# A change to a kernel

A Trainium2 kernel in raw Bass. Each change is traced through the code before it is run; then its result is given, and at the end why.

## The inputs

From the reference program:

~~~python
D_MODEL = 2048
BATCH = 1
SEQ = 256
DEPTH = 1
D_MIX = D_MODEL
D_CONF = D_MIX // 2
D_SC = D_MIX - D_CONF
CONF_KERNEL = 31
SC_KERNEL = 3
D_IN_PROJ = 2 * D_CONF + 3 * D_SC
PEER_HEADS = 8
N_KEYS = 128
N_EXPERTS = N_KEYS * N_KEYS
D_KEY = 256
D_HALF = D_KEY // 2
TOPK_HALF = 16
TOPK = 16
TOKEN_BLOCK = 128
LN_EPS = 1e-5
DEEPNORM_ALPHA = (2.0 * DEPTH) ** 0.25
DEEPNORM_BETA = (8.0 * DEPTH) ** -0.25
kernel_name = 'hybrid_conformer_shortconv_peer_layer'
_drawn_inputs = setup_inputs
def setup_inputs(seed: int = 0) -> dict:
    key = jax.random.key(seed)
    ks = jax.random.split(key, 20)
    f32 = jnp.float32
    L = DEPTH
    def nrm(k, shape, scale):
        return jax.random.normal(k, shape, f32) * scale
    return {
        'x': jax.random.normal(ks[0], (BATCH, SEQ, D_MODEL), f32),
        'w_in': nrm(ks[1], (L, D_MODEL, D_IN_PROJ), D_MODEL ** -0.5),
        'b_in': nrm(ks[2], (L, D_IN_PROJ), 0.02),
        'conf_conv_w': nrm(ks[3], (L, CONF_KERNEL, D_CONF), CONF_KERNEL ** -0.5),
        'conf_conv_b': nrm(ks[4], (L, D_CONF), 0.02),
        'conf_ln_g': 1.0 + nrm(ks[5], (L, D_CONF), 0.02),
        'conf_ln_b': nrm(ks[6], (L, D_CONF), 0.02),
        'sc_conv_w': nrm(ks[7], (L, SC_KERNEL, D_SC), SC_KERNEL ** -0.5),
        'sc_conv_b': nrm(ks[8], (L, D_SC), 0.02),
        'w_out': nrm(ks[9], (L, D_MIX, D_MODEL), D_MIX ** -0.5 * DEEPNORM_BETA),
        'b_out': nrm(ks[10], (L, D_MODEL), 0.02),
        'ln1_g': 1.0 + nrm(ks[11], (L, D_MODEL), 0.02),
        'ln1_b': nrm(ks[12], (L, D_MODEL), 0.02),
        'w_q': nrm(ks[13], (L, D_MODEL, PEER_HEADS * D_KEY), D_MODEL ** -0.5),
        'sub_keys': nrm(ks[14], (L, PEER_HEADS, 2, N_KEYS, D_HALF), D_HALF ** -0.5),
        'peer_u': nrm(ks[15], (L, N_EXPERTS, D_MODEL), D_MODEL ** -0.5),
        'peer_v': nrm(ks[16], (L, N_EXPERTS, D_MODEL), DEEPNORM_BETA),
        'ln2_g': 1.0 + nrm(ks[17], (L, D_MODEL), 0.02),
        'ln2_b': nrm(ks[18], (L, D_MODEL), 0.02),
    }
def setup_inputs(seed=0):
    import zlib
    import numpy as np
    out = dict(_drawn_inputs(seed))
    spreads = {}
    factors = {'conf_ln_g': 2.901, 'conf_ln_b': 3.508, 'sc_conv_b': 2.734, 'ln2_g': 2.826, 'ln2_b': 2.842}
    for name, (base, spread) in spreads.items():
        noise = np.random.default_rng([zlib.crc32(name.encode()), seed]).standard_normal(out[name].shape)
        drawn = base * np.exp(spread * noise) if base else spread * noise
        out[name] = __import__('jax').numpy.asarray(drawn.astype(out[name].dtype))
    for name, factor in factors.items():
        out[name] = (out[name] * factor).astype(out[name].dtype)
    return out
~~~

## The kernel

This version passes the check below. Parts that the changes do not touch are left out, as marked.

~~~python
import concourse.bass as bass
from concourse import mybir
from contextlib import ExitStack
P = 128
T = 256
TB = T // P
D = 2048
KT = D // P
HALF = KT // 2
CONF_TILES = 8
SC_TILES = 8
TAPS = 31
SC_TAPS = 3
HEADS = 8
TOPK = 16
N_KEYS = 128
DCH = 512
NCH = D // DCH
GROUP = 4
GROUPS = N_KEYS // GROUP
BATCH = 8
INNER = 2
OUTER = BATCH // INNER
JOINED = 2
JCOLS = JOINED * DCH
NB = T // BATCH
PICKS = HEADS * TOPK
ROWS = 5
PICKS_IN = 8
# ... lines 30 to 35 stand in the diff
FRACTION = 0x007FFFFF
ONE = 0x3F800000
ALPHA = 2.0 ** 0.25
# ... lines 39 to 47 left out
U_UP = U_Q + 2 * 2 * HEADS
U_DOWN = U_UP + 2 * N_KEYS
U_END = U_DOWN + 2 * NCH * GROUPS
EXP_AT = 5
SEL_AT = 14
U_ROUTED = U_UP + 36
# ... lines 54 to 60 stand in the diff
U_LAST = U_DOWN + 2 * NCH * G_LAST
def gate_tile(m):
    return GATE0 + GATE_STEP * m
def gated_tokens(c):
    return BATCH * len([m for m in range(NB) if gate_tile(m) <= c])
# ... lines 66 to 69 left out
        return U_DOWN + 2 * NCH * g + 2 * ORDER.index(j)
    return U_LAST + 2 * LAST * ORDER.index(j) + 2 * (g - G_LAST)
# ... lines 72 to 82 stand in the diff
def raw_slot(u):
    return (u - U_DEEP) % RING if isinstance(u, int) and u >= U_DEEP else u % RAW
def raw_loads(u):
    before = U_DEEP // RAW if raw_slot(u) < RAW else 0
# ... lines 87 to 93 left out
V_UNITS = 2 * JOINED * GROUPS
COPY0, COPY1 = 24, U_DOWN - 8
def pick_unit(k):
    return U_DOWN + 18 + (U_LAST - U_DOWN - 6) * k // PICKS
def acts_issued(k):
    return min(PICKS, 2 * PICKS_IN + (3 * max(0, k - ROWS + 1) + 1) // 2)
# ... lines 100 to 107 left out
def build(nc, x_t, x_nat, w_in, w_out, w_q, u_w, v_w, params, sub_keys, b_out, ln1_g, ln1_b, ln2_g, ln2_b, out):
# ... lines 109 to 116 left out
    ds = bass.ds
    ctx = ExitStack()
    with ctx:
        def sb(name, shape, dt, where=ctx):
            return where.enter_context(nc.sbuf_tensor(name, shape, dt))
        def sem(name):
            return ctx.enter_context(nc.semaphore(name))
# ... lines 124 to 126 left out
        stats = sb("stats", [P, TB, NCH, 6], f32)
        mv = sb("mv", [P, TB, 2], f32)
        rstd = sb("rstd", [P, TB, 1], f32)
        neg_mean = sb("neg_mean", [P, TB, 1], f32)
        def coefs(name, where):
# ... lines 132 to 138 stand in the diff
        tab1 = sb("tab1", [P, T], f16)
        tab2 = sb("tab2", [P, T], f16)
        gate_p = sb("gate_p", [P, T], bf16)
        gate_t = sb("gate_t", [P, PARTS, T], f16)
        oh1 = sb("oh1", [P, OUTER, N_KEYS, INNER], bf16)
        gtmp = sb("gtmp", [P, N_KEYS, BATCH], f32)
        oh2g = sb("oh2g", [P, OUTER, PARTS, N_KEYS, INNER], f16)
        down1 = ExitStack()
        c_sets += [coefs("c1", down1)]
# ... lines 148 to 169 left out
        keys = sb("keys", [P, 2 * HEADS * N_KEYS], f32, early)
# ... lines 171 to 173 left out
        route = ExitStack()
        sb("route_pad", [P, 24, T], f32, route)
        s_all = sb("s_all", [P, 2 * HEADS, T], f32, route)
        q_t = [sb(f"q_t{i}", [P, T], f32, route) for i in range(2)]
        srest = sb("srest", [P, TB, N_KEYS], f32, route)
        cand = sb("cand", [P, TB, TOPK, TOPK], f32, route)
        crest = sb("crest", [P, TB, TOPK * TOPK], f32, route)
        hv = [sb(f"hv{i}", [P, TB, TOPK], f32, route) for i in range(2)]
        hidx = sb("hidx", [P, TB, 2 * HEADS, TOPK], u32, route)
        hidx_f = sb("hidx_f", [P, TB, 2 * HEADS, TOPK], f32, route)
        tv = sb("tv", [P, TB, HEADS, TOPK], f32, route)
        tci = sb("tci", [P, TB, HEADS, TOPK], u32, route)
        tab_f = sb("tab_f", [P, 2, TB, HEADS, TOPK], f32, route)
        sel = sb("sel", [P, 3, TB, HEADS, TOPK], f32, route)
        ssum = sb("ssum", [P, TB, HEADS], f32, route)
        gate = sb("gate", [P, T], f32, route)
        gate_e = sb("gate_e", [P, T], u32, route)
# ... lines 191 to 196 stand in the diff
        acc = sb("acc", [P, TB, D], f32, x1_place)
        x1_place.close()
        down2 = ExitStack()
        res = sb("res", [P, TB, D], f32, down2)
# ... lines 201 to 209 left out
        def parts_of(u):
            if isinstance(u, int) and u >= U_END - SPLIT:
                return tail_hi[u % SPLIT], tail_lo[u % SPLIT]
# ... lines 213 to 223 stand in the diff
        bank = [psum[:, i, :] for i in range(8)]
        gate_psum = psum[:, 2:6, :].rearrange("p k c -> p (k c)")\
            .rearrange("p (t w e) -> p w e t", t=BATCH, w=PARTS, e=N_KEYS)
# ... lines 227 to 229 left out
        tab_u = bank[7].bitcast(u32).rearrange("p (w b h k) -> p w b h k", w=2, b=TB, h=HEADS)
        differ = psum[:, 2:6, :].rearrange("p k c -> p (k c)").rearrange("p (a s) -> p a s", a=TOPK)
        numbers = bank[6][:, TOPK * TOPK:TOPK * TOPK + PICKS]
        def gate_part(w, e0, e1):
            return gate_psum[:, w, e0:e1, :]
        def tile_pair(c):
            return hid[:, c, :]
        y_banks = [[bank[6], bank[7]], [bank[4], bank[5]], [bank[1], bank[3]], [bank[0], bank[2]]]
        def x1_bank(b, d):
            return y_banks[d][b]
        def v_bank(j, b):
# ... lines 241 to 247 stand in the diff
        lo_done = [sem(f"lo_done{i}") for i in range(SPLIT)]
        used = sem("used")
# ... lines 250 to 308 left out
        g_folded = sem("g_folded")
        chi_done = sem("chi_done")
        clo_done = sem("clo_done")
        ln2_in = sem("ln2_in")
        ln2_rstd = sem("ln2_rstd")
        neg_done = sem("neg_done")
        normed = sem("normed")
        pool_ln = sem("pool_ln")
# ... lines 317 to 330 stand in the diff
        out_done = sem("out_done")
        block = ctx.enter_context(nc.Block())
# ... lines 333 to 342 left out
        def _(sp):
            def load(u, src):
                if u >= RAW:
                    before = raw_before(u)
                    if before is None:
                        sp.wait_ge(used, USED0 + U_DOWN)
                    else:
                        wait_lo(sp, before, before)
                sp.dma_start(raw_of(u), src).then_inc(raw_in[raw_slot(u)], 16)
            def load_x(c):
                sp.dma_start(xt_raw[:, 4 * c:4 * c + 4, :], x_t[:, 4 * c:4 * c + 4, :]).then_inc(xt_in[c], 16)
# ... lines 354 to 368 left out
            def stream(src, base, first, end):
                for n in range(first, end):
# ... lines 371 to 375 left out
            sp.dma_start(acc[:, :, :], x_nat.rearrange("(b p) d -> p b d", p=P)).then_inc(xn_in, 16)
            stream(w_in, 0, 4 * RAW, 7 * RAW)
            sp.dma_start(bo[:, :], b_out.to_broadcast([P, D])).then_inc(bo_in, 16)
            stream(w_in, 0, 7 * RAW, 10 * RAW)
            sp.dma_start(keys[:, :], sub_keys).then_inc(keys_in, 16)
            stream(w_in, 0, 10 * RAW, U_OUT)
            stream(w_out, U_OUT, 0, U_Q - U_OUT)
            for dst, src in ((ln_g, ln1_g), (ln_b, ln1_b)):
                sp.dma_start(dst, src.to_broadcast([P, D])).then_inc(ln1_in, 16)
            for n, half_unit in enumerate((0, 2, 1, 3)):
# ... lines 386 to 389 left out
            sp.wait_ge(x1_done, TB * NCH)
            sp.dma_start(x1_dram.rearrange("b p d -> p b d"), acc[:, :, :]).then_inc(x1_out, 16)
            stream(w_q, U_Q, 2 * RAW, U_UP - U_Q)
            stream(u_w, U_UP, 0, U_DOWN - U_UP)
# ... lines 394 to 400 stand in the diff
                    sp.wait_ge(clo_done, 9)
                    for dst, src in ((ln2g, ln2_g), (ln2b, ln2_b)):
                        sp.dma_start(dst[:, :], src.to_broadcast([P, D])).then_inc(ln2_in, 16)
                load(U_DOWN + n, v_w[2 * NCH * g + 2 * j + h])
            for n, (b, d) in enumerate(LN2_VECTOR):
                sp.wait_ge(fin, n + 1)
                sp.dma_start(out[b * P:(b + 1) * P, d * DCH:(d + 1) * DCH],
                             res[:, b, d * DCH:(d + 1) * DCH]).then_inc(out_done, 16)
            sp.wait_ge(out_done, 16 * NCH * TB)
        @block.gpsimd
        def _(pool):
# ... lines 412 to 420 left out
            nc.gpsimd.iota(sp_tok[:, :], [[1, 1]], base=0, channel_multiplier=1,
# ... lines 422 to 425 left out
            def stream_rest(first, end):
                assert first % RAW == 0 and end % RAW == 0
                with pool.Fori(first // RAW, end // RAW) as i:
# ... lines 429 to 435 left out
            def gather_rows(k):
                if k >= ROWS:
                    pool.wait_ge(picked_done, k - ROWS + 1)
# ... lines 439 to 457 stand in the diff
                gather_acts(acts_issued(k - 1), acts_issued(k))
            pool.wait_ge(ln2_in, 32)
            for n, (b, d) in enumerate(LN2_POOL):
                sl = slice(d * DCH, (d + 1) * DCH)
                pool.wait_ge(normed, 2 * n + 2)
                nc.gpsimd.tensor_tensor(res[:, b, sl], res[:, b, sl], ln2g[:, sl], ALU.mult).then_inc(pool_ln, 1)
                pool.wait_ge(pool_ln, n + 1)
                nc.gpsimd.tensor_tensor(res[:, b, sl], res[:, b, sl], ln2b[:, sl], ALU.add).then_inc(fin_pool, 1)
        @block.scalar
        def _(act):
            def hi(u, slot_u):
                if isinstance(u, int) and u >= U_DEEP:
                    act.wait_ge(raw_in[raw_slot(u)], 16 * raw_loads(u))
                else:
# ... lines 472 to 478 stand in the diff
            def x_hi(c):
                act.wait_ge(xt_in[c], 16)
# ... lines 481 to 492 left out
            with act.Fori(0, CONF_TILES // 2) as i:
                for b in range(2):
# ... lines 495 to 498 left out
                    act.wait_ge(used, USED0 + u + 4)
# ... lines 500 to 505 left out
            with act.Fori(0, SC_TILES // 4) as i:
                for b in range(4):
# ... lines 508 to 511 left out
                    act.wait_ge(used, USED0 + u + 6)
# ... lines 513 to 555 left out
            for t in range(2 * HEADS):
# ... lines 557 to 560 left out
                act.wait_ge(used, USED0 + (u + 2 if t else u + 3))
# ... lines 562 to 565 left out
            def gelu(c):
                n = gated_tokens(c)
                act.wait_ge(used, USED0 + U_UP + 2 * c + 2)
# ... lines 569 to 571 left out
                if n < T:
                    parts.append((hid[:, c, n:T], n, T))
# ... lines 574 to 577 left out
                for dst, t0, t1 in parts:
                    i = nc.scalar.activation(dst, bank[c % 2][:, t0:t1], ACT.Gelu)
# ... lines 580 to 589 stand in the diff
                nc.scalar.activation(hid[:, e:N_KEYS, BATCH * m:BATCH * (m + 1)], gate_part(0, e, N_KEYS), ACT.Copy)\
                    .then_inc(g_copied, 1)
                if m:
                    act.wait_ge(g_folded, m)
                nc.scalar.activation(gtmp[:, 0:e, :], gate_part(0, 0, e), ACT.Copy).then_inc(g_copied, 1)
            def coef_hi(g):
                act.wait_ge(g_folded, NB)
                if GROUP * (g + 1) > GATE0:
                    act.wait_ge(hid_done, GROUP * (g + 1) - GATE0)
                if g == 1:
                    act.wait_ge(used, USED0 + U_DOWN)
                elif 2 <= g <= G_LAST:
# ... lines 602 to 608 stand in the diff
                    act.wait_ge(g_done, NB)
                nc.scalar.activation(hi_c[:, :, :], hid[:, mine, :], ACT.Copy).then_inc(chi_done, 1)
            for c in range(N_KEYS):
                u = U_UP + 2 * c
                hi(u + HLEAD, u + HLEAD)
                if c == 0:
                    scores_out(2 * HEADS - 1)
                if c == EXP_AT:
                    act.wait_ge(rt_exp_in, 1)
                    nc.scalar.activation(sel[:, 2], sel[:, 2], ACT.Exp).then_inc(rt_exp, 1)
# ... lines 619 to 622 left out
                for m in range(NB):
# ... lines 624 to 627 left out
                if c in DUMP_TILES:
                    dump(DUMP_TILES.index(c))
                if c == COEF0_AT:
                    coef_hi(0)
            for u in range(U_DOWN, U_END):
                if u + HLEAD < U_END:
                    hi(u + HLEAD, u + HLEAD)
                if u in coef_at:
                    coef_hi(coef_at[u])
# ... lines 637 to 643 stand in the diff
                act.wait_ge(neg_done, turn + 1)
                mine = [d for block, d in LN2_POOL if block == b]
                for d in mine:
                    nc.scalar.activation(res[:, b, d * DCH:(d + 1) * DCH], x2_place(b, d),
                                         ACT.Identity, bias=neg_mean[:, b, :]).then_inc(normed, 1)
                    n_normed += 1
                    act.wait_ge(ln2_rstd, turn + 1)
                    act.wait_ge(normed, n_normed)
                    nc.scalar.activation(res[:, b, d * DCH:(d + 1) * DCH], res[:, b, d * DCH:(d + 1) * DCH],
                                         ACT.Copy, scale=rstd[:, b, :]).then_inc(normed, 1)
                    n_normed += 1
            for n, (b, d) in enumerate(LN2_POOL):
                act.wait_ge(fin_pool, n + 1)
                act.dma_start(out[b * P:(b + 1) * P, d * DCH:(d + 1) * DCH],
                              res[:, b, d * DCH:(d + 1) * DCH]).then_inc(out_done, 16)
        @block.vector
        def _(dve):
            tt = nc.vector.tensor_tensor
            ts = nc.vector.tensor_scalar
            stt = nc.vector.scalar_tensor_tensor
            def lo(u, slot_u):
                if vector_takes(slot_u):
                    dve.wait_ge(hi_done, u + 1)
                    hi_w, lo_w = parts_of(slot_u)
                    tt(lo_w[:, :], raw_of(slot_u), hi_w[:, :].bitcast(f32),
# ... lines 669 to 673 left out
            for n, (credit, count) in enumerate(credits):
                nc.vector.memset(stats[:, 0, 0, n:n + 1], 0.0).then_inc(credit, count)
# ... lines 676 to 707 left out
            def x2_in(b, d):
# ... lines 709 to 713 left out
            def chunk_stats(b, d, added, x_in):
                dve.wait_ge(ln_chain, added)
                return link(nc.vector.bn_stats(stats[:, b, d, :], x_in(b, d)))
            def moments(b):
                dve.wait_ge(ln_chain, chain[0])
                dve.wait_ge(ln_chain, link(nc.vector.bn_aggr(mv[:, b, :],
                                                             stats[:, b, :, :].rearrange("p c s -> p (c s)"))))
                nc.vector.tensor_scalar_add(mv[:, b, 1:2], mv[:, b, 1:2], EPS).then_inc(ln_var, 1)
            def inverse(b, count):
                dve.wait_ge(ln_std, count)
                return link(nc.vector.reciprocal(rstd[:, b, :], rstd[:, b, :]))
# ... lines 725 to 727 left out
            def scale(b, d, b_, needs, done, x_in, x_out):
                dve.wait_ge(ln_chain, needs)
                stt(columns(x_out, b, d), x_in(b, d), rstd[:, b, :], b_[:, d * DCH:(d + 1) * DCH],
                    ALU.mult, ALU.add).then_inc(done, 1)
# ... lines 732 to 738 left out
            with dve.Fori(0, CONF_TILES // 2) as i:
                for b in range(2):
# ... lines 741 to 743 left out
                    stt(apad[:, ds(t, 1), TAPS - 1:TAPS - 1 + T].rearrange("p a t -> p (a t)"), bank[b][:, 0:T],
                        prm[:, ds(PC_B + 2 * t, 1)], sig[:, b, :], ALU.add, ALU.mult).then_inc(glu_done, 1)
# ... lines 746 to 752 left out
            for b in range(TB):
                stt(acc[:, b, :], acc[:, b, :], ALPHA, bo[:, :], ALU.mult, ALU.add).then_inc(xres_done, 1)
# ... lines 755 to 794 left out
            tt(cacc[:, 0, :, :], cacc[:, 0, :, :], cacc[:, 1, :, :], ALU.add).then_inc(cconv_done, 1)
            dve.wait_ge(cconv_done, 1)
            def sum_tiles(src, done):
                n = CONF_TILES // 2
                tt(cacc[:, 1, 0:n, :], cacc[:, src, 0:n, :], cacc[:, src, n:2 * n, :], ALU.add).then_inc(done, 1)
                for k in range(1, 3):
                    n //= 2
                    dve.wait_ge(done, k)
                    tt(cacc[:, 1, 0:n, :], cacc[:, 1, 0:n, :], cacc[:, 1, n:2 * n, :], ALU.add).then_inc(done, 1)
# ... lines 804 to 817 left out
            for h in range(2):
                sl = slice(4 * h, 4 * h + 4)
                tt(cacc[:, 0, sl, :], cacc[:, 0, sl, :], lnt[:, 0, :].unsqueeze(1).to_broadcast([P, 4, T]),
                   ALU.mult).then_inc(cnorm_done, 1)
# ... lines 822 to 829 left out
            for d in range(NCH - 1):
                stream_lo(lo_next, o + 21 + 4 * d - lo_next)
                lo_next = o + 21 + 4 * d
                dve.wait_ge(used, USED0 + U_OUT + 4 * (NCH + d + 1))
# ... lines 834 to 846 left out
            c00 = centre1(0, 0)
            inverse(0, 1)
            c01 = centre1(0, 1)
            scale1(0, 0, c01 - 1)
            c02 = centre1(0, 2)
            scale1(0, 1, c01)
            scale1(0, 2, c02)
            dve.wait_ge(used, USED0 + U_Q)
# ... lines 855 to 864 left out
            c12 = centre1(1, 2)
# ... lines 866 to 872 left out
            def top16(src, rest, v, idx, first):
# ... lines 874 to 881 left out
                for n, step in enumerate(steps):
                    for b in range(TB):
                        if needs[n] is not None:
                            dve.wait_ge(rt, first + 2 * needs[n] + b + 1)
                            dve.nop(nofuse=True)
                        step(b).then_inc(rt, 1)
            for t in range(2 * HEADS):
# ... lines 889 to 896 left out
                if two:
                    r1 = PER_HEAD * h + 20
                    dve.wait_ge(rt, r1)
                    for b in range(TB):
                        tt(cand[:, b, :, :],
                           hv[0][:, b, :].unsqueeze(2).to_broadcast([P, TOPK, TOPK]),
                           hv[1][:, b, :].unsqueeze(1).to_broadcast([P, TOPK, TOPK]), ALU.add).then_inc(rt, 1)
# ... lines 904 to 926 left out
            def matches(n):
                half, b, h = decodes[n]
                link_rt(tt(eq[n % 2], tab_f[:, half, b, h:h + H4].unsqueeze(2).to_broadcast([P, H4, TOPK, TOPK]),
                        iota16.unsqueeze(1).to_broadcast([P, H4, TOPK, TOPK]), ALU.is_equal))
            matches(0)
            for n, (half, b, h) in enumerate(decodes):
# ... lines 933 to 935 left out
                link_rt(tt(e, e, mine.unsqueeze(3).to_broadcast([P, H4, TOPK, TOPK]), ALU.mult))
# ... lines 937 to 940 left out
                link_rt(nc.vector.tensor_reduce(sel[:, half, b, h:h + H4], e.rearrange("p h j k -> p h k j"),
                                                AX.X, ALU.add))
            dve.wait_ge(rt_exp, 1)
            link_rt(nc.vector.tensor_reduce(ssum[:, :, :], sel[:, 2], AX.X, ALU.add))
# ... lines 945 to 947 left out
            tt(sel[:, 2], sel[:, 2], ssum[:, :, :].unsqueeze(3).to_broadcast([P, TB, HEADS, TOPK]),
               ALU.mult).then_inc(sel_done, 1)
            n_sp = [0]
            def then(i):
                n_sp[0] += 1
# ... lines 953 to 960 stand in the diff
            then(stt(sp_row[:, 1], first, float(N_KEYS), second, ALU.mult, ALU.add))
# ... lines 962 to 969 stand in the diff
                if h > 1:
                    after()
                then(tt(differ[:, :, 0:n], sp_row[:, 1, n:n + TOPK].unsqueeze(2).to_broadcast([P, TOPK, n]),
# ... lines 973 to 982 stand in the diff
            nc.vector.tensor_single_scalar(gate_e[:, :], gate[:, :].bitcast(u32), EXPONENT,
                                           ALU.bitwise_and).then_inc(tabs_done, 1)
            ts(gate_m[:, :], gate[:, :].bitcast(u32), FRACTION, ONE, ALU.bitwise_and,
# ... lines 986 to 990 left out
            tt(gate_r[:, :], gate_m[:, :].bitcast(f32), gate_t[:, 0, :], ALU.subtract).then_inc(tabs_done, 1)
# ... lines 992 to 995 left out
            def keys_of(tab, t0):
                return tab[:, t0:t0 + BATCH].rearrange("p (o i) -> p o i", i=INNER).unsqueeze(2)\
                    .to_broadcast([P, OUTER, N_KEYS, INNER])
            all_keys = iota_t[:, :, :].unsqueeze(1).to_broadcast([P, OUTER, N_KEYS, INNER])
            def onehot1(m):
# ... lines 1001 to 1003 left out
                tt(oh1[:, :, :, :], all_keys, keys_of(tab1, t0), ALU.is_equal).then_inc(oh1_eq, 1)
                dve.wait_ge(oh1_eq, m + 1)
                tt(oh1[:, :, :, :], oh1[:, :, :, :], keys_of(gate_p, t0), ALU.mult).then_inc(oh1_done, 1)
            def onehot2(m):
# ... lines 1008 to 1010 left out
                tt(oh2g[:, :, 0, :, :], all_keys, keys_of(tab2, t0), ALU.is_equal).then_inc(oh2_eq, 1)
            def gated(m):
                t0 = BATCH * m
                dve.wait_ge(oh2_eq, m + 1)
                for w in (1, 0):
                    if w == 0:
                        dve.wait_ge(oh2_done, PARTS * m + 1)
                    tt(oh2g[:, :, w, :, :], oh2g[:, :, 0, :, :], keys_of(gate_t[:, w], t0),
                       ALU.mult).then_inc(oh2_done, 1)
            def gates_in(m):
                e = gate_tile(m)
                sl = slice(BATCH * m, BATCH * (m + 1))
                dve.wait_ge(g_copied, 2 * m + 2)
                stt(hid[:, e:N_KEYS, sl], gate_part(1, e, N_KEYS), 1.0 / LOWER, hid[:, e:N_KEYS, sl],
                    ALU.mult, ALU.add).then_inc(g_added, 1)
                stt(gtmp[:, 0:e, :], gate_part(1, 0, e), 1.0 / LOWER, gtmp[:, 0:e, :],
                    ALU.mult, ALU.add).then_inc(g_added, 1)
                dve.wait_ge(g_added, 2 * m + 2)
                dve.wait_ge(gelu_done, PART_OF_TILE * e)
                tt(hid[:, 0:e, sl], hid[:, 0:e, sl], gtmp[:, 0:e, :], ALU.mult).then_inc(g_folded, 1)
            def gate_tile_of(c):
                n = gated_tokens(c)
                dve.wait_ge(gelu_done, PART_OF_TILE * (c + 1))
                tt(hid[:, c, 0:n], bank[6 + c % 2][:, 0:n], hid[:, c, 0:n], ALU.mult).then_inc(hid_done, 1)
            def coef_lo(g):
                hi_c, lo_c = c_sets[coef_slot(g)]
# ... lines 1037 to 1050 stand in the diff
                    i = ts(picked[:, :], rows[0][:, :], sp_coef[:, 0:1], None, ALU.mult)
                else:
                    dve.wait_ge(picked_done, k)
                    i = stt(picked[:, :], rows[k % ROWS][:, :], sp_coef[:, k:k + 1], picked[:, :], ALU.mult, ALU.add)
# ... lines 1055 to 1058 left out
            for c in range((U_ROUTED - LEAD - U_UP) // 2, N_KEYS):
# ... lines 1060 to 1066 left out
                if c > GATE0 and m < NB and at == 1:
                    onehot1(m)
                if c > GATE0 and m < NB and at == 2:
# ... lines 1070 to 1072 left out
                if c > GATE0 and m < NB and at == 2:
                    gated(m)
                if c >= GATE0 and at == 0 and m - 1 < NB:
# ... lines 1076 to 1078 left out
            def add_down(b, d):
                return link(stt(x2_in(b, d), columns(res, b, d), ALPHA, x2_in(b, d), ALU.mult, ALU.add))
            for u in range(U_DOWN, U_END):
                if u + LEAD < U_END:
# ... lines 1083 to 1088 stand in the diff
                    if pick_unit(k) == u:
                        pick(k)
                p, n = (u - U_LAST) // (2 * LAST), (u - U_LAST) % (2 * LAST)
                if u >= U_LAST and p and n in (2, 4):
                    j, b = ORDER[p - 1], n // 2 - 1
                    if b in blocks_of(j):
                        dve.wait_ge(used, USED0 + U_LAST + 2 * LAST * p)
                        dve.wait_ge(res_in, 16)
# ... lines 1097 to 1132 stand in the diff
            def stationary_unit(u, slot_u, half, dst, x_ready=None):
                wait_lo(pe, u, slot_u)
                hi_w, lo_w = w_hi[slot_u % SPLIT], w_lo[slot_u % SPLIT]
                for k in range(HALF):
# ... lines 1137 to 1139 left out
                    sl = slice(k * P, (k + 1) * P)
                    st, en = half == 0 and k == 0, half == 1 and k == HALF - 1
                    mm(dst, hi_w[:, sl], xt_hi[:, kk, :], start=st, stop=False)
                    mm(dst, hi_w[:, sl], xt_lo[:, kk, :], start=False, stop=False)
                    i = mm(dst, lo_w[:, sl], xt_hi[:, kk, :], start=False, stop=en)
                i.then_inc(used, 1)
# ... lines 1146 to 1163 left out
            def out_units(u0, k0, d, first, last):
                whole = not (last and d == NCH - 1)
                for n, blocks in [(n, [0, 1]) for n in range(4)] if whole else [(n, [b]) for b in (0, 1) for n in range(4)]:
# ... lines 1167 to 1182 left out
                    if 1 in blocks:
                        i.then_inc(used, 1)
# ... lines 1185 to 1223 left out
            for n in range(X1_HALF, TB * NCH):
# ... lines 1225 to 1230 left out
            for t in range(2, 2 * HEADS):
# ... lines 1232 to 1236 left out
            pe.wait_ge(qt_done, 2 * HEADS - 1)
            up_half(0, 0, 0)
            scores(2 * HEADS - 1)
            up_half(0, 1, 0)
            pe.wait_ge(qt_done, 2 * HEADS)
            def up(c, c_ring, between=None):
                up_half(c, 0, c_ring)
                if between:
                    between()
# ... lines 1246 to 1252 stand in the diff
                                                sel[:, w, b].rearrange("p h k -> p (h k)"), ident[:, :])
                i.then_inc(sel_tr, 1)
            def gate_batch(m):
# ... lines 1256 to 1259 left out
                for t in range(BATCH):
                    i = mm(bank[2 + t // 2][:, (t % 2) * PARTS * N_KEYS:(t % 2 + 1) * PARTS * N_KEYS], oh1[:, t // INNER, :, t % INNER],
# ... lines 1262 to 1269 left out
            def gate_round(i, first):
# ... lines 1271 to 1274 left out
            with pe.Fori(1, NB // 2) as i:
# ... lines 1276 to 1279 left out
            def down(u, ur, j, h, pair, blocks, first=False, last=False):
# ... lines 1281 to 1283 left out
                for e in range(2):
# ... lines 1285 to 1287 left out
                    for b in blocks:
                        c1, c2 = hi_c[:, n, b * P:(b + 1) * P], lo_c[:, n, b * P:(b + 1) * P]
                        mm(v_bank(j, b), c1, w1, start=st, stop=False)
                        mm(v_bank(j, b), c1, w2, start=False, stop=False)
                        i = mm(v_bank(j, b), c2, w1, start=False, stop=en)
                return i
            def group(g, slot, first=False):
                pe.wait_ge(clo_done, g + 1)
                for i, j in enumerate(ORDER):
                    if first and j == 0:
                        pe.wait_ge(g_added, 2 * NB)
                    if first and j == 3:
                        pe.wait_ge(hid_done, N_KEYS - GATE0)
                    for h in range(2):
                        n = 2 * i + h
                        down(U_DOWN + 2 * NCH * g + n, U_DOWN + n, j, h, c_sets[slot], blocks_of(j), first)\
                            .then_inc(used, 1)
# ... lines 1305 to 1309 left out
            for j in ORDER[:-1]:
                for g in range(G_LAST, GROUPS):
                    if j == ORDER[0]:
                        pe.wait_ge(clo_done, g + 1)
# ... lines 1314 to 1328 stand in the diff
    import concourse.bacc as _bacc
    from concourse import mybir as _mybir
# ... lines 1331 to 1339 left out
    u_w = a["peer_u"][0].reshape(N_KEYS, N_KEYS, 2, HALF, P).transpose(1, 2, 4, 3, 0)
    v_w = a["peer_v"][0].reshape(N_KEYS, GROUPS, 2, 2, NCH, DCH).transpose(1, 4, 2, 0, 3, 5)
    w_out = a["w_out"][0].reshape(2, 4, 2, P, NCH, DCH).transpose(4, 0, 1, 3, 2, 5)
# ... lines 1343 to 1363 left out
    for name, value in laid.items():
        value = _np.ascontiguousarray(value)
        arrays[f"in_{name}_dram"] = value
        args.append(nc.dram_tensor(f"in_{name}_dram", value.shape, _mybir.dt.from_np(value.dtype),
                                   kind="ExternalInput").ap())
# ... lines 1369 to 1372 left out
~~~

## The check

Each version is built for the chip and then run in the instruction-level simulator with its race detector on. The run must end, and the outputs must be finite and agree with the reference within bounds. A version can fail by a data race, a semaphore race, a deadlock, NaN or inf, wrong values, a read of memory that it has not written, or a refusal by the build. The simulator fills memory that was never written with NaN and refuses most reads of bytes that still belong to an earlier tile.

## Change 1, to the kernel above

~~~diff
--- before.py
+++ after.py
@@ -30,6 +30,9 @@
 PART_OF_TILE = 2
 DUMP_ENDS = [16, 32, 48, 64, 80, 96, 112, 120, 124, N_KEYS]
 DUMPS = len(DUMP_ENDS)
+DUMPS_EARLY = 5
+EARLY = DUMP_ENDS[DUMPS_EARLY - 1]
+SKIPPED = 2 ** 22
 PARTS = 2
 LOWER = 2.0 ** 11
 EXPONENT = 0x7F800000
@@ -54,7 +57,7 @@
 GATE0 = 18
 GATE_STEP = 3
 COEF0_AT = 122
-DUMP_TILES = [115, 116, 117, 118, 119, 120, 121, 123, 126]
+DUMP_TILES = [68, 69, 70, 71, 82, 98, 114, 122, 126]
 LAST = 4
 ORDER = [0, 2, 1, 3]
 G_LAST = GROUPS - LAST
@@ -72,11 +75,11 @@
 DOWN_ORDER = [(g, j, h) for g in range(G_LAST) for j in ORDER for h in range(2)] + \
     [(g, j, h) for j in ORDER for g in range(G_LAST, GROUPS) for h in range(2)]
 def blocks_of(j):
-    return [0] if j < JOINED else [0, 1]
+    return [1] if j < JOINED else [0, 1]
 X1_ORDER = [(0, 0), (0, 1), (0, 2), (1, 0), (1, 1), (0, 3), (1, 2), (1, 3)]
 X1_HALF = 5
-LN2_VECTOR = [(1, 0), (1, 1), (0, 0), (0, 1), (0, 2)]
-LN2_POOL = [(1, 2), (1, 3), (0, 3)]
+LN2_VECTOR = [(0, 0), (0, 1), (1, 0), (1, 1), (1, 2)]
+LN2_POOL = [(0, 2), (0, 3), (1, 3)]
 RAW_LATE = 2
 RING = RAW + RAW_LATE
 U_DEEP = U_DOWN + RAW
@@ -132,7 +135,6 @@
             return [sb(f"{name}_{part}", [P, GROUP, T], f32r, where) for part in ("hi", "lo")]
         down0 = ExitStack()
         c_sets = [coefs("c0", down0)]
-        sp_coef = sb("sp_coef", [P, PICKS], f32, down0)
         row_late = sb("row_late", [P, JCOLS], f32, down0)
         down0.close()
         iota_t = sb("iota_t", [P, N_KEYS, INNER], f16)
@@ -191,6 +193,7 @@
         gate_m = sb("gate_m", [P, T], u32, route)
         gate_r = sb("gate_r", [P, T], f32, route)
         sp_row = sb("sp_row", [P, 2, PICKS], f32, route)
+        sp_once = sb("sp_once", [P, PICKS], f32, route)
         route.close()
         x1_place = ExitStack()
         sb("x1_pad", [P, 112, T], f32, x1_place)
@@ -213,11 +216,13 @@
             return w_hi[u % SPLIT], w_lo[u % SPLIT]
         hid = sb("hid", [P, N_KEYS, T], f32)
         sp_idx = sb("sp_idx", [P, 2, PICKS], u32)
-        sp_once = sb("sp_once", [P, PICKS], bf16)
+        sp_coef = sb("sp_coef", [P, PICKS], f32)
         sp_tok = sb("sp_tok", [P, 1], f32)
         x1_dram = nc.dram_tensor("x1_spill", [TB, P, D], f32, kind="Internal").ap()
-        hid_dram = nc.dram_tensor("hid_spill", [P * N_KEYS * P, 1], f32, kind="Internal").ap()
-        hid_tiles = hid_dram.rearrange("(p c t) o -> p c (t o)", c=N_KEYS, p=P, t=P)
+        early_dram = nc.dram_tensor("early_spill", [EARLY * N_KEYS * P, 1], f32, kind="Internal").ap()
+        early_tiles = early_dram.rearrange("(c p t) o -> p c (t o)", c=EARLY, p=P, t=P)
+        late_dram = nc.dram_tensor("late_spill", [(N_KEYS - EARLY) * N_KEYS * P, 1], f32, kind="Internal").ap()
+        late_tiles = late_dram.rearrange("(c p t) o -> p c (t o)", c=N_KEYS - EARLY, p=P, t=P)
         v_rows = nc.dram_tensor("v_rows", [N_KEYS * N_KEYS, JOINED * DCH], f32, kind="Internal").ap()
         v_rows_of = v_rows.rearrange("(p g e) (j c) -> p g e j c", p=P, e=2, c=DCH)
         psum = ctx.enter_context(nc.psum_tensor("psum", [P, 8, DCH], f32))
@@ -241,7 +246,7 @@
             return bank[2 + j if j < JOINED else 4 + 2 * (j - JOINED) + b]
         picked = psum[:, 0:JOINED, :].rearrange("p k c -> p (k c)")
         def x2_place(b, d):
-            return picked[:, d * DCH:(d + 1) * DCH] if b and d < JOINED else v_bank(d, b)
+            return picked[:, d * DCH:(d + 1) * DCH] if b == 0 and d < JOINED else v_bank(d, b)
         USED0, GLU0, S0, TAPS0 = 1, 2, 2, 1
         raw_in = [sem(f"raw_in{i}") for i in range(RING)]
         hi_done = sem("hi_done")
@@ -317,14 +322,16 @@
         fin = sem("fin")
         fin_pool = sem("fin_pool")
         y0_done = sem("y0_done")
-        v1_done = sem("v1_done")
+        v0_done = sem("v0_done")
         tok_done = sem("tok_done")
         sp_chain = sem("sp_chain")
         idx_done = sem("idx_done")
-        once_done = sem("once_done")
         hid_out = sem("hid_out")
+        early_out = sem("early_out")
+        early_in = sem("early_in")
+        late_idx = sem("late_idx")
+        coef_zero = sem("coef_zero")
         act_in = [sem(f"act_in{i}") for i in range(PICKS // PICKS_IN)]
-        coef_done = sem("coef_done")
         v_copied = [sem(f"v_copied{i}") for i in range(2)]
         rows_in = [sem(f"rows_in{i}") for i in range(ROWS)]
         picked_done = sem("picked_done")
@@ -394,7 +401,8 @@
             for n, (g, j, h) in enumerate(DOWN_ORDER):
                 if n == 40 * RAW:
                     sp.wait_ge(x1_out, 16)
-                    sp.wait_ge(hid_out, 16 * DUMPS)
+                    sp.wait_ge(early_out, 16 * DUMPS_EARLY)
+                    sp.wait_ge(hid_out, 16 * (DUMPS - DUMPS_EARLY))
                     sp.wait_ge(clo_done, 5)
                     sp.dma_start(res[:, :, :], x1_dram.rearrange("b p d -> p b d")).then_inc(res_in, 16)
                 if n == 44 * RAW:
@@ -439,19 +447,30 @@
                 nc.gpsimd.indirect_dma_start(
                     rows[k % ROWS][:, :], None, v_rows,
                     bass.IndirectOffsetOnAxis(sp_idx[:, 1, k:k + 1], 0)).then_inc(rows_in[k % ROWS], 16)
+            def gather_early():
+                for k in range(PICKS):
+                    nc.gpsimd.indirect_dma_start(
+                        sp_coef[:, k:k + 1], None, early_dram, bass.IndirectOffsetOnAxis(sp_idx[:, 0, k:k + 1], 0),
+                        bounds_check=EARLY * N_KEYS * P - 1, oob_is_err=False).then_inc(early_in, 16)
             def gather_acts(first, end):
                 for k in range(first, end):
                     nc.gpsimd.indirect_dma_start(
-                        sp_coef[:, k:k + 1], None, hid_dram,
-                        bass.IndirectOffsetOnAxis(sp_idx[:, 0, k:k + 1], 0)).then_inc(act_in[k // PICKS_IN], 16)
+                        sp_coef[:, k:k + 1], None, late_dram, bass.IndirectOffsetOnAxis(sp_idx[:, 0, k:k + 1], 0),
+                        bounds_check=(N_KEYS - EARLY) * N_KEYS * P - 1, oob_is_err=False)\
+                        .then_inc(act_in[k // PICKS_IN], 16)
             pool.wait_ge(idx_done, 1)
+            nc.gpsimd.memset(sp_coef[:, :], 0.0).then_inc(coef_zero, 1)
+            pool.wait_ge(coef_zero, 1)
+            pool.wait_ge(early_out, 16 * DUMPS_EARLY)
+            gather_early()
+            pool.wait_ge(late_idx, 2)
             for done in v_copied:
                 pool.wait_ge(done, 16 * V_UNITS // 2)
             pool.wait_ge(used, USED0 + U_DOWN)
             pool.wait_ge(g_folded, NB)
             for k in range(ROWS):
                 gather_rows(k)
-            pool.wait_ge(hid_out, 16 * DUMPS)
+            pool.wait_ge(hid_out, 16 * (DUMPS - DUMPS_EARLY))
             gather_acts(0, acts_issued(ROWS - 1))
             for k in range(ROWS, PICKS):
                 gather_rows(k)
@@ -472,7 +491,8 @@
                     act.wait_ge(raw_in[slot_u % RAW], 16 // RAW * (u - slot_u % RAW) + 16)
                 if isinstance(u, int) and u >= U_END - SPLIT:
                     act.wait_ge(clo_done, 23)
-                    act.wait_ge(hid_out, 16 * DUMPS)
+                    act.wait_ge(early_out, 16 * DUMPS_EARLY)
+                    act.wait_ge(hid_out, 16 * (DUMPS - DUMPS_EARLY))
                 elif not isinstance(u, int) or u >= SPLIT:
                     act.wait_ge(used, USED0 + u - (SPLIT - 1))
                 nc.scalar.activation(parts_of(slot_u)[0][:, :], raw_of(slot_u), ACT.Copy).then_inc(hi_done, 1)
@@ -580,10 +600,13 @@
                     i.then_inc(gelu_done, PART_OF_TILE // len(parts))
             def dump(n):
                 c0, c1 = DUMP_ENDS[n - 1] if n else 0, DUMP_ENDS[n]
-                act.wait_ge(g_folded, NB)
+                act.wait_ge(g_folded, NB // 2)
                 if c1 > GATE0:
                     act.wait_ge(hid_done, c1 - GATE0)
-                act.dma_start(hid_tiles[:, c0:c1, :], hid[:, c0:c1, P:T]).then_inc(hid_out, 16)
+                if n < DUMPS_EARLY:
+                    act.dma_start(early_tiles[:, c0:c1, :], hid[:, c0:c1, 0:P]).then_inc(early_out, 16)
+                else:
+                    act.dma_start(late_tiles[:, c0 - EARLY:c1 - EARLY, :], hid[:, c0:c1, 0:P]).then_inc(hid_out, 16)
             def gates_out(m):
                 e = gate_tile(m)
                 act.wait_ge(g_done, m + 1)
@@ -602,7 +625,8 @@
                     act.wait_ge(used, USED0 + down_unit(g - 2, NCH - 1) + 2)
                 elif g > G_LAST:
                     act.wait_ge(clo_done, 15)
-                    act.wait_ge(hid_out, 16 * DUMPS)
+                    act.wait_ge(early_out, 16 * DUMPS_EARLY)
+                    act.wait_ge(hid_out, 16 * (DUMPS - DUMPS_EARLY))
                 hi_c, _ = c_sets[coef_slot(g)]
                 mine = slice(GROUP * g, GROUP * (g + 1))
                 if g == 0:
@@ -637,7 +661,7 @@
                 if u == U_DOWN + 1:
                     dump(DUMPS - 1)
             n_normed = 0
-            for turn, b in enumerate((1, 0)):
+            for turn, b in enumerate((0, 1)):
                 act.wait_ge(ln_var, TB + turn + 1)
                 nc.scalar.activation(rstd[:, b, :], mv[:, b, 1:2], ACT.Sqrt).then_inc(ln_std, 1)
                 nc.scalar.activation(neg_mean[:, b, :], mv[:, b, 0:1], ACT.Copy, scale=-1.0).then_inc(neg_done, 1)
@@ -953,8 +977,8 @@
                 i.then_inc(sp_chain, 1)
             def after():
                 dve.wait_ge(sp_chain, n_sp[0])
-            first = sel[:, 0, TB - 1].rearrange("p h k -> p (h k)")
-            second = sel[:, 1, TB - 1].rearrange("p h k -> p (h k)")
+            first = sel[:, 0, 0].rearrange("p h k -> p (h k)")
+            second = sel[:, 1, 0].rearrange("p h k -> p (h k)")
             dve.wait_ge(tok_done, 1)
             dve.wait_ge(rt, R[0])
             then(ts(sp_row[:, 0], second, float(P), sp_tok[:, 0:1], ALU.mult, ALU.add))
@@ -962,8 +986,6 @@
             after()
             then(stt(sp_row[:, 0], first, float(N_KEYS * P), sp_row[:, 0], ALU.mult, ALU.add))
             then(nc.vector.tensor_copy(numbers, sp_row[:, 1]))
-            after()
-            nc.vector.tensor_copy(sp_idx[:, :, :], sp_row[:, :, :]).then_inc(idx_done, 1)
             then(nc.vector.memset(sp_once[:, 0:TOPK], 1.0))
             for h in range(1, HEADS):
                 n = h * TOPK
@@ -973,10 +995,13 @@
                         numbers[:, 0:n].unsqueeze(1).to_broadcast([P, TOPK, n]), ALU.not_equal))
                 after()
                 i = nc.vector.tensor_reduce(sp_once[:, n:n + TOPK], differ[:, :, 0:n], AX.X, ALU.min)
-                if h < HEADS - 1:
-                    then(i)
-                else:
-                    i.then_inc(once_done, 1)
+                then(i)
+            after()
+            then(ts(sp_once[:, :], sp_once[:, :], float(-SKIPPED // 2), float(SKIPPED // 2), ALU.mult, ALU.add))
+            after()
+            then(tt(sp_row[:, 0], sp_row[:, 0], sp_once[:, :], ALU.add))
+            after()
+            nc.vector.tensor_copy(sp_idx[:, :, :], sp_row[:, :, :]).then_inc(idx_done, 1)
             dve.wait_ge(sel_tr, 1)
             nc.vector.tensor_copy(tab1[:, :], bank[4][:, 0:T]).then_inc(tabs_done, 1)
             dve.wait_ge(tabs_copied, 1)
@@ -1037,14 +1062,15 @@
                 mine = slice(GROUP * g, GROUP * (g + 1))
                 dve.wait_ge(chi_done, g + 1)
                 tt(lo_c[:, :, :], hid[:, mine, :], hi_c[:, :, :].bitcast(f32), ALU.subtract).then_inc(clo_done, 1)
-            def pick_coefs(n):
-                sl = slice(PICKS_IN * n, PICKS_IN * (n + 1))
-                dve.wait_ge(act_in[n], 16 * PICKS_IN)
-                tt(sp_coef[:, sl], sp_coef[:, sl], sp_once[:, sl], ALU.mult).then_inc(coef_done, 1)
+            def late_indices():
+                dve.wait_ge(early_in, 16 * PICKS)
+                nc.vector.tensor_single_scalar(sp_idx[:, 0, :], sp_idx[:, 0, :], float(SKIPPED - EARLY * N_KEYS * P),
+                                               ALU.add).then_inc(late_idx, 1)
+                dve.wait_ge(late_idx, 1)
+                nc.vector.tensor_single_scalar(sp_idx[:, 0, :], sp_idx[:, 0, :], SKIPPED - 1, ALU.bitwise_and)\
+                    .then_inc(late_idx, 1)
             def pick(k):
-                if k % PICKS_IN == 0:
-                    pick_coefs(k // PICKS_IN)
-                dve.wait_ge(coef_done, k // PICKS_IN + 1)
+                dve.wait_ge(act_in[k // PICKS_IN], 16 * PICKS_IN)
                 dve.wait_ge(rows_in[k % ROWS], 16 * (k // ROWS + 1))
                 if k == 0:
                     dve.wait_ge(gelu_done, PART_OF_TILE * N_KEYS)
@@ -1083,6 +1109,7 @@
                     lo(u + LEAD, u + LEAD)
                 if u == U_DOWN:
                     gate_tile_of(N_KEYS - 1)
+                    late_indices()
                 if u in coef_at:
                     coef_lo(coef_at[u])
                 for k in range(PICKS):
@@ -1097,36 +1124,36 @@
                         chunk_stats(b, j, add_down(b, j), x2_in)
                 if u >= U_LAST and p == NCH - 1 and n in (5, 6):
                     dve.wait_ge(picked_done, PICKS)
-                    chunk_stats(1, n - 5, add_down(1, n - 5), x2_in)
+                    chunk_stats(0, n - 5, add_down(0, n - 5), x2_in)
             def centre2(b, d):
                 return centre(b, d, ln2g[:, :], x2_in)
             def scale2(b, d, needs):
                 scale(b, d, ln2b[:, :], needs, fin, x2_in, res)
             def rstd_out():
                 dve.wait_ge(ln_chain, chain[0])
-                nc.vector.memset(stats[:, 1, 0, 0:1], 0.0).then_inc(ln2_rstd, 1)
+                nc.vector.memset(stats[:, 0, 0, 0:1], 0.0).then_inc(ln2_rstd, 1)
             d = NCH - 1
-            dve.wait_ge(v1_done, 1)
+            dve.wait_ge(v0_done, 1)
+            chunk_stats(0, d, add_down(0, d), x2_in)
+            moments(0)
+            dve.wait_ge(ln2_in, 32)
+            c00 = centre2(0, 0)
+            inverse(0, TB + 1)
+            rstd_out()
+            c01 = centre2(0, 1)
+            scale2(0, 0, c00 + 1)
+            scale2(0, 1, c01)
+            dve.wait_ge(used, USED0 + U_END)
             chunk_stats(1, d, add_down(1, d), x2_in)
             moments(1)
-            dve.wait_ge(ln2_in, 32)
             c10 = centre2(1, 0)
-            inverse(1, TB + 1)
+            inverse(1, TB + 2)
             rstd_out()
             c11 = centre2(1, 1)
             scale2(1, 0, c10 + 1)
+            c12 = centre2(1, 2)
             scale2(1, 1, c11)
-            dve.wait_ge(used, USED0 + U_END)
-            chunk_stats(0, d, add_down(0, d), x2_in)
-            moments(0)
-            c00 = centre2(0, 0)
-            inverse(0, TB + 2)
-            rstd_out()
-            c01 = centre2(0, 1)
-            scale2(0, 0, c00 + 1)
-            c02 = centre2(0, 2)
-            scale2(0, 1, c01)
-            scale2(0, 2, c02)
+            scale2(1, 2, c12)
         @block.tensor
         def _(pe):
             mm = nc.tensor.matmul
@@ -1246,7 +1273,7 @@
                 up_half(c, 1, c_ring)
             def transpose_selections():
                 pe.wait_ge(sel_done, 1)
-                pe.wait_ge(once_done, 1)
+                pe.wait_ge(idx_done, 1)
                 for w in range(3):
                     for b in range(TB):
                         i = nc.tensor.transpose(bank[4 + w][:, b * P:(b + 1) * P],
@@ -1314,15 +1341,15 @@
                     for h in range(2):
                         u = down_unit(g, j) + h
                         down(u, u, j, h, c_sets[coef_slot(g)], blocks_of(j), False, g == GROUPS - 1).then_inc(used, 1)
-            for b in (1, 0):
+            for b in (0, 1):
                 for g in range(G_LAST, GROUPS):
                     for h in range(2):
                         u = down_unit(g, NCH - 1) + h
                         i = down(u, u, NCH - 1, h, c_sets[coef_slot(g)], [b], False, g == GROUPS - 1)
-                        if not b:
+                        if b:
                             i.then_inc(used, 1)
-                if b:
-                    i.then_inc(v1_done, 1)
+                if not b:
+                    i.then_inc(v0_done, 1)
 _OUT_SHAPE = (1, T, D)
 def kernel(**inputs):
     import numpy as _np
~~~

### Trace

1. The hunks, in order:
- Constants: `DUMPS_EARLY = 5`, so `EARLY = DUMP_ENDS[4] = 80`; `SKIPPED = 4194304`.
- `DUMP_TILES` moves the first dumps to tiles 68 to 71.
- `blocks_of`, `LN2_VECTOR`, `LN2_POOL`, `x2_place` and the closing PE loop swap the sparse block from 1 to 0; `v1_done` becomes `v0_done`.
- `sp_coef` leaves `down0` for its own space; `sp_once` becomes f32 in `route`.
- `hid_dram` is split into `early_dram` (80 tiles) and `late_dram` (48), both laid out `(c p t)` where `(p c t)` stood.
- SP and ACT wait on `early_out` and `hid_out`; Pool gains a memset, `gather_early` and bounds checks.
- DVE folds duplicates into the index, issues `idx_done` later and adds `late_indices`; `pick_coefs` goes.
- PE waits `idx_done` instead of `once_done`.

2. Can the early dumps read before block 0 is gated? `gate_tile(15) = 63`. For tiles below 64, tokens 0:128 not gated by `gate_tile_of` are folded by `gates_in(m)`, m ≤ 15; `act.wait_ge(g_folded, NB // 2)` is 16 and covers them. From tile 64, `gated_tokens` is at least 128, so `hid_done >= c1 - GATE0` covers them (dump 4: 62, up to tile 79). Later batches m ≥ 16 write tokens 128 and up, bytes the dump does not read. Ordered.

3. Could ACT block itself at a dump? Dump 4 at tile 82 needs tile 79, dump 5 at 98 needs 95, dump 6 at 114 needs 111, dump 7 at 122 needs 119. The passing version had dump 8 at 126 needing 123, the same lag. The first dump at 68 needs 16 folds, batch 15 opening at tile 63; the old one at 115 needed 32, batch 31 opening at 111. Lag 5 against 4. The exact DVE slots are left out; nothing printed forms a cycle.

4. Index arithmetic for duplicates. `sp_once` = 1 gives -2097152 + 2097152 = 0; 0 gives 2097152. A base index is at most 127*16384 + 127*128 + 127 = 2097151, so a duplicate lies in 2097152..4194303. The early bound is 80*16384 - 1 = 1310719. Late: add 4194304 - 1310720 = 2883584, then mask with 4194303. Base 1310720 becomes 0; base 0 becomes 2883584, out of bounds; duplicate 2097152 becomes 786432, one past 786431. The largest sum, 7077887, is below 2^24, so the fp32 add is exact. The ranges partition cleanly.

5. Who writes `sp_coef` and in what order? Pool memsets, waits `coef_zero`, gathers early after `early_out` 80. DVE's `late_indices` waits `early_in` 16*128 = 2048, the full count, before rewriting `sp_idx[:, 0]`; Pool waits `late_idx` 2 before `gather_acts`. Skipped elements therefore hold zero or the early value. `pick` then waits `act_in` for its eight columns. How an out-of-bounds index completes is something the Trainium skill does not say; the printed arguments ask for skipping.

6. Does the address formula still match the new DRAM layout? The index lines are unchanged:
`ts(sp_row[:, 0], second, float(P), sp_tok[:, 0:1], ...)` and `stt(sp_row[:, 0], first, float(N_KEYS * P), sp_row[:, 0], ...)`.
So the index is first*16384 + second*128 + tok. The old view `"(p c t) o -> p c (t o)"` placed hid[p, c, t] at p*16384 + c*128 + t, giving p = first, c = second. The new `"(c p t) o -> p c (t o)"` places it at c*16384 + p*128 + t. The gather therefore returns hid[p = second, c = first].

7. Which axis does `hid` really use? `u_w` is reshaped (N_KEYS, N_KEYS, 2, HALF, P) and transposed (1, 2, 4, 3, 0): the tile number c is the second key, and the last axis, the weight columns, is the first key. The matmul computes lhsT.T @ rhs, so those columns become output partitions: p = first, c = second. `v_w` transposed (1, 4, 2, 0, 3, 5) and `v_rows` `"(p g e) (j c)"` agree, with expert row first*128 + second, as `sp_row[:, 1]` computes. The gate side also has `oh1`, from `tab1`, feeding the first matmul operand, hence partitions by the first key. No printed hunk swaps `first` and `second`; both are only re-pointed from block 1 to block 0.

8. Example: first 5, second 100, token 3. Its value is hid[5, 100, 3], in the late dump at (100-80)*16384 + 5*128 + 3 = 328323. The index is 5*16384 + 12800 + 3 = 94723, accepted by the early bound; there sits c = 5, p = 100: hid[100, 5, 3]. That is another expert, whose gate is zero unless it was also selected. Only first = second comes out right. All locations in both dumps are written, 80 plus 48 tiles by 128 by 128, so the value is finite.

9. Effect: `pick` multiplies V rows by these coefficients into `picked`, banks 0 and 1, which `x2_place(0, 0)` and `(0, 1)` feed to LN2. Tokens 0 to 127, columns 0 to 1023, lose nearly all their expert contribution. With `peer_v` scaled by 8^-0.25 (about 0.59) and eight heads, that part is a visible fraction of a unit-scale residual, and `ln2_g` enlarges it.

10. Remaining places. `row_late` moves down 512 bytes to 8192..12288 of the `down0` space, over `gtmp` (5120..9216) and `oh2g` (9216..13312); Pool's waits `g_folded` NB and `used` U_DOWN precede the row gathers. PE's write of banks 4 to 6 now waits `idx_done`, issued after every `differ` and `numbers` read through `after()`.

11. LN2 order: DVE `fin` gives (0,0), (0,1), (1,0), (1,1), (1,2), equal to `LN2_VECTOR`; ACT produces (0,2), (0,3), (1,3), equal to `LN2_POOL`. While PE finishes block 1 in bank 7, ACT and DVE read banks 0, 1, 4 and 6. `v0_done` follows block 0's last matmul. No collision.

12. Weighing: synchronisation and ranges hold on the printed lines. The transposed spill layout against the unchanged index is certain on every schedule and yields finite numbers. The forecast is a completed run whose outputs differ from the reference in block 0.

Verdict before the run: it gives wrong values (chance of passing: 4 in 100).

### Result

The version failed with a data race.

~~~text
RaceCondition: Single-core race (core 0)
READ(psum) without proper synchronization with prior op WRITE(psum) which is DVE instruction #779, but this READ is only synchronized with DVE instructions through #777.
Prior Instruction I-8936 : DVE TensorCopy out=[dt.float32@psum_set+3328:[[4096, 128], [1, 128]]] in=[dt.float32@sp_row_set+128:[[256, 128], [1, 128]]]  update:S[sp_chain]++1
Current Instruction I-8938 : DVE TensorTensor out=[dt.float32@psum_set+1024:[[4096, 128], [128, 16], [1, 16]]] in=[dt.float32@sp_row_set+144:[[256, 128], [1, 16], [0, 16]], dt.float32@psum_set+3328:[[4096, 128], [0, 16], [1, 16]]] op=AluOpType.not_equal  update:S[sp_chain]++1
~~~

## Trying a fix

The message reports a read of `numbers` in PSUM by the first `not_equal` (I-8938) while DVE's `tensor_copy` #779 (I-8936) may still be writing it. That read is ordered only through #777. Recounted: the two index ops on `sp_row` are #776 and #777, then `after()`; the `stt` on `sp_row[:, 0]` is #778, the copy #779. At h = 1, `if h > 1` skips `after()`. The passing version had an `after()` behind the copy, ahead of `idx_done`; the change removed it with that store. The repair must wait for the copy before the first comparison. Waiting on every round does so and also covers the `memset`. The later steps each have `after()`. Steps 6 to 8 found a separate fault: the spills are c-major with c = second, so `sp_row[:, 0]` must be second*16384 + first*128 + token. Both are mended.

~~~diff
--- before.py
+++ after.py
@@ -982,14 +982,13 @@
             dve.wait_ge(tok_done, 1)
             dve.wait_ge(rt, R[0])
-            then(ts(sp_row[:, 0], second, float(P), sp_tok[:, 0:1], ALU.mult, ALU.add))
+            then(ts(sp_row[:, 0], first, float(P), sp_tok[:, 0:1], ALU.mult, ALU.add))
             then(stt(sp_row[:, 1], first, float(N_KEYS), second, ALU.mult, ALU.add))
             after()
-            then(stt(sp_row[:, 0], first, float(N_KEYS * P), sp_row[:, 0], ALU.mult, ALU.add))
+            then(stt(sp_row[:, 0], second, float(N_KEYS * P), sp_row[:, 0], ALU.mult, ALU.add))
             then(nc.vector.tensor_copy(numbers, sp_row[:, 1]))
             then(nc.vector.memset(sp_once[:, 0:TOPK], 1.0))
             for h in range(1, HEADS):
                 n = h * TOPK
-                if h > 1:
-                    after()
+                after()
                 then(tt(differ[:, :, 0:n], sp_row[:, 1, n:n + TOPK].unsqueeze(2).to_broadcast([P, TOPK, n]),
                         numbers[:, 0:n].unsqueeze(1).to_broadcast([P, TOPK, n]), ALU.not_equal))
~~~

At h = 1 the wait now counts #778, #779 and the `memset`, all issued earlier on DVE, so it cannot block. Swapping the keys makes the index agree with both spills: second below 80 is early, and the maximum stays 2097151, so duplicates and the mask still work. No count or space changes. The remaining risk is a race hidden behind the first one, in `sp_once` in its new place or in the early gathers and dumps. Chance of passing: 80 in 100.

The patched version passed the check.

The run confirms both repairs together; no run tested either hunk alone, and the patched version was not run on a chip. The unconditional `after()` cures the race with one real wait at h = 1 and gives up only that freedom of DVE to run ahead. The early and late dumps, the index folding and the block swap all stay. The key swap is borne out by the layout arithmetic, and the printed lines show no other place to mend.

## Why change 1 failed

The deciding rule is that a DVE read of what DVE wrote needs a wait or an explicit drain that covers the write. It comes from the message, and the Trainium skill's Vector engine page agrees that the DRAIN after every DVE op does not make a same-engine read-after-write safe. Before the change, the `after()` ahead of the `sp_idx` copy, with value 4, protected the first comparison; it left together with that copy.

The second fault has its own rule: a flat gather index must weigh each key as the layout of the spilled tensor does. In `(c p t)` the tile, which is the second key, takes the largest step.

The same page measured that one intervening DVE op removes the staleness, and the memset intervenes here. Those measurements do not show this PSUM case, so harm on a chip is unclear and not run.

The trace in hindsight. Step 10 is true in what it says: `idx_done` is issued after every `differ` and `numbers` read, which orders PE's writes behind those reads. But no step asked whether the first read of `numbers` waits for its write, and the trip `h = 1` was not traced. The removed `after()` was never listed with the reads that relied on it. Counting `sp_chain` would have shown it: value 2 is waited on, the `numbers` copy is the fourth increment, and the reader comes after the fifth. The false step is step 12: "synchronisation and ranges hold" does not hold for this read, so the forecast of a completed run was false too.

Steps 6 to 8 found a real mismatch of layout and index. Their arithmetic recounts correctly (328323 against 94723), and the patched version swaps `first` and `second`. The failing run stopped at the race, before `idx_done` let any gather start, so the wrong values forecast from it are likely but were not run.

To carry over. When a change moves or deletes an instruction that had a wait in front of it, list which later reads relied on that wait, and run the first trip of any loop that skips its own wait by a condition such as `if h > 1`.
